# A change to a kernel

A Trainium2 kernel in raw Bass. Each change is traced through the code before it is run; then its result is given, and at the end why.

## The inputs

From the reference program:

~~~python
D_MODEL = 1024
BATCH = 1
SEQ = 128
DEPTH = 2
DEC_BATCH = 1
DEC_SEQ = 512
PAST_LEN = 128
GRID_W = 64
CHUNK = 128
D_MIX = D_MODEL
D_GMLP = D_MIX // 2
D_MLSTM = D_MIX - D_GMLP
H_GMLP = 4
H_MLSTM = 4
DH = D_MLSTM // H_MLSTM
CONV_K = 3
N_KEYS = 128
N_EXPERTS = N_KEYS * N_KEYS
PEER_HEADS = 8
PEER_TOPK = 16
D_KEY = 256
D_HALF = D_KEY // 2
N_GATES = 4 * H_MLSTM
D_IN = 2 * D_GMLP + 4 * D_MLSTM + N_GATES
SPLITS = [D_GMLP, 2 * D_GMLP, 2 * D_GMLP + 2 * D_MLSTM, 2 * D_GMLP + 3 * D_MLSTM, 2 * D_GMLP + 4 * D_MLSTM]
EPS = 1e-6
kernel_name = 'hybrid_gmlp_mlstm_peer_diffusion_step'
_drawn_inputs = setup_inputs
def setup_inputs(seed: int = 0) -> dict:
    key = jax.random.key(seed)
    ks = jax.random.split(key, 24)
    nrm = lambda k, shape, s: s * jax.random.normal(k, shape, jnp.float32)
    f_off = jnp.linspace(3.0, 6.0, H_MLSTM)
    z_off = jnp.zeros((H_MLSTM,), jnp.float32)
    gate_off = jnp.stack([z_off, f_off, z_off, f_off])
    return {
        'x_prompt': nrm(ks[0], (BATCH, SEQ, D_MODEL), 1.0),
        'x_sample': nrm(ks[1], (DEC_BATCH, DEC_SEQ, D_MODEL), 1.0),
        'state_C': nrm(ks[2], (DEC_BATCH, DEPTH, 2, H_MLSTM, DH, DH), DH ** -0.5),
        'state_n': nrm(ks[3], (DEC_BATCH, DEPTH, 2, H_MLSTM, DH), 1.0),
        'state_m': nrm(ks[4], (DEC_BATCH, DEPTH, 2, H_MLSTM), 0.5),
        'c': nrm(ks[5], (DEC_BATCH, D_MODEL), 1.0),
        'c_ctx': nrm(ks[6], (D_MODEL,), 1.0),
        'w_mod': nrm(ks[7], (DEPTH, D_MODEL, 6 * D_MODEL), 0.5 * D_MODEL ** -0.5),
        'b_mod': nrm(ks[8], (DEPTH, 6 * D_MODEL), 0.02),
        'w_in': nrm(ks[9], (DEPTH, D_MODEL, D_IN), D_MODEL ** -0.5),
        'b_gate': gate_off[None] + nrm(ks[10], (DEPTH, 4, H_MLSTM), 0.1),
        'conv_w': nrm(ks[11], (DEPTH, CONV_K, CONV_K, 2 * D_MLSTM), 0.3),
        'w_s': nrm(ks[12], (DEPTH, H_GMLP, CHUNK, CHUNK), CHUNK ** -0.5),
        'b_s': 1.0 + nrm(ks[13], (DEPTH, H_GMLP, CHUNK), 0.1),
        'mlstm_norm_w': 1.0 + nrm(ks[14], (DEPTH, D_MLSTM), 0.05),
        'w_out': nrm(ks[15], (DEPTH, D_MIX, D_MODEL), D_MIX ** -0.5),
        'peer_wq': nrm(ks[16], (DEPTH, D_MODEL, PEER_HEADS * D_KEY), D_MODEL ** -0.5),
        'peer_keys': nrm(ks[17], (DEPTH, PEER_HEADS, 2, N_KEYS, D_HALF), D_HALF ** -0.5),
        'peer_u': nrm(ks[18], (DEPTH, N_EXPERTS, D_MODEL), D_MODEL ** -0.5),
        'peer_v': nrm(ks[19], (DEPTH, N_EXPERTS, D_MODEL), 0.5),
        'final_norm_w': 1.0 + nrm(ks[20], (D_MODEL,), 0.05),
    }
def setup_inputs(seed=0):
    import zlib
    import numpy as np
    out = dict(_drawn_inputs(seed))
    spreads = {}
    factors = {'state_C': 4.438, 'state_n': 4.2, 'state_m': 6.365, 'mlstm_norm_w': 4.339}
    for name, (base, spread) in spreads.items():
        noise = np.random.default_rng([zlib.crc32(name.encode()), seed]).standard_normal(out[name].shape)
        drawn = base * np.exp(spread * noise) if base else spread * noise
        out[name] = __import__('jax').numpy.asarray(drawn.astype(out[name].dtype))
    for name, factor in factors.items():
        out[name] = (out[name] * factor).astype(out[name].dtype)
    return out
~~~

## The kernel

This version passes the check below. Parts that the changes do not touch are left out, as marked.

~~~python
from contextlib import ExitStack
import concourse.bass as bass
# ... lines 3 to 9 stand in the diff
P = 128
D = 1024
KD = D // P
SAMPLE_TILES = 4
TILES = SAMPLE_TILES + 1
CTX = TILES - 1
T = TILES * P
# ... lines 17 to 21 left out
R = 2 * HEADS
ROWS = 64
D_G = 512
D_IN = 2 * D_G + 4 * D_G + 4 * HEADS
N_KEYS = 128
N_EXPERTS = N_KEYS * N_KEYS
# ... lines 28 to 31 left out
DENSE = 3
ND = DENSE * P
# ... lines 34 to 39 stand in the diff
class Lane:
    def __init__(self, eng, own):
        self.eng, self.own, self.sent, self.settled = eng, own, {}, {}
    def do(self, ins, sem=None):
        sem = self.own if sem is None else sem
# ... lines 45 to 48 left out
        for name, (sem, n) in self.sent.items():
# ... lines 50 to 52 left out
def build(nc, io):
    ctx = ExitStack()
    cleared = []
    def sb(name, shape, dt=F32):
        return ctx.enter_context(nc.sbuf_tensor(name, shape, dt))
    def sem(name):
        s = ctx.enter_context(nc.semaphore(name))
        cleared.append(s)
        return s
    with ctx:
        x_res = sb("x_res", [P, TILES, D])
        y_nat = sb("y_nat", [P, TILES, D])
        big = sb("big", [P, 32000])
        gates_area = sb("gates_area", [P, 4480])
        kn_area = sb("kn_area", [P, 2560])
        ident = sb("ident", [P, P])
# ... lines 69 to 88 left out
        exp_base = sb("exp_base", [P, 1])
        spare = sb("spare", [P, 2])
        gate_dram = nc.dram_tensor("expert_gates", (N_KEYS, P, ND), F32, kind="Internal").ap()
        den = sb("den", [P, 2, HEADS])
        ps = ctx.enter_context(nc.psum_tensor("ps", [P, 8, 512], F32))
        def carve(area, at, *shape, dt=None):
            n = 1
            for s in shape:
                n *= s
            v = area[:, at:at + n]
            if dt is not None:
                v = v.bitcast(dt)
            if len(shape) == 2:
                return v.rearrange("p (a b) -> p a b", a=shape[0])
            if len(shape) == 3:
                return v.rearrange("p (a b c) -> p a b c", a=shape[0], b=shape[1])
            return v
        mrow = big[0:2, 21504:21504 + 2 * D].rearrange("p (a n) -> p a n", a=2)
        h_t = carve(big, 0, KD, T)
# ... lines 108 to 113 stand in the diff
        hm = vs
        p_w = carve(big, 5120 + 8192, R, T)
        kw = carve(big, 5120 + 8192 + R * T, 2, D_G)
        cn = carve(big, 5120, R, VA)
        hn = carve(big, 5120 + R * VA, HEADS, VA)
        k_n = carve(kn_area, 0, TILES, D_G)
        gate_b = carve(kn_area, 0, 2, D)
# ... lines 121 to 139 left out
        gate_s = carve(big, 5120, N_KEYS, P)
# ... lines 141 to 148 left out
        v_s = [big[:, 30720:31744], y_nat[:, 2, :]]
        u_s = [y_nat[:, n, :].rearrange("p (k e) -> p k e", e=P) for n in range(2)]
        g_s = [gates_area[:, 4096:4096 + ND], kn_area[:, 2048:2048 + ND]]
# ... lines 152 to 155 left out
        def pair(q):
            return ps[:, 2 * q:2 * q + 2, :].rearrange("p a b -> p (a b)")
# ... lines 158 to 162 left out
        with nc.Block() as block:
            @block.sync
            def _(sp):
                sp.dma_start(x_res[:, 0:SAMPLE_TILES, :], io["x_sample"].rearrange("a (t p) d -> p (a t) d", p=P)).then_inc(s_in, 16)
                sp.dma_start(x_res[:, CTX, :], io["x_prompt"].rearrange("a p d -> (a p) d")).then_inc(s_in, 16)
                sp.dma_start(cond_t[:, :, :], io["cond_t"]).then_inc(s_in, 16)
                sp.dma_start(bmod_t[:, :, :], io["bmod_t"]).then_inc(s_in, 16)
                sp.wait_ge(s_in, 64)
# ... lines 171 to 189 left out
            def _(act):
                act.wait_ge(s_in, 64)
                nc.scalar.activation(cond_t[:, :, :], cond_t[:, :, :], ACT.Silu).then_inc(s_cond, 1)
# ... lines 193 to 199 left out
        with nc.Block() as block:
            @block.sync
            def _(sp):
                for j in range(NB):
                    if j >= 2:
                        sp.wait_ge(s_wm_used, j - 1)
                    sp.dma_start(wq[j % 2], wmod[j // 6, j % 6]).then_inc(s_wm[j % 2], 16)
# ... lines 207 to 227 left out
            def _(act):
                for j in range(NB):
                    act.wait_ge(s_wm_used, j + 1)
                    if j >= 2:
                        act.wait_ge(s_mcol, j - 1)
                    act.activation(mrow[:, j % 2, :], ps[0:2, 2 * (j % 2):2 * (j % 2) + 2, :].rearrange("p a b -> p (a b)"),
                                   ACT.Copy).then_inc(s_mrow, 1)
            @block.vector
            def _(dve):
                for j in range(NB):
                    l, m = j // 6, j % 6
                    dve.wait_ge(s_mcol, j + 1)
                    dve.scalar_tensor_tensor(
                        out=mod_t[:, l, 8 * m:8 * m + 8, :],
                        in0=ps[:, 4 + j % 2, 0:16].rearrange("p (a b) -> p a b", b=2),
                        scalar=1.0 if m in (1, 4) else 0.0,
                        in1=bmod_t[:, l, 8 * m:8 * m + 8].unsqueeze(2).broadcast_to([P, 8, 2]),
                        op0=ALU.add, op1=ALU.add).then_inc(s_mod, 1)
        s_gu = [ctx.enter_context(nc.semaphore(f"u_row_{k}")) for k in range(USLOTS)]
        s_gv = [ctx.enter_context(nc.semaphore(f"v_row_{k}")) for k in range(VSLOTS)]
        with nc.Fori(0, DEPTH) as l:
            L = bass.ds(l, 1)
            def of(name, pattern):
                return io[name][L].rearrange(pattern)
            win = io["w_in"][L].rearrange("a (k p) n -> p (a k) n", p=P)
            s_w = [sem(f"w_{n}") for n in ("uv", "qk", "vo", "out", "q0", "q1")]
            with nc.Block() as block:
                @block.sync
                def _(sp):
# ... lines 257 to 261 left out
                    sp.dma_start(normw[:, :], of("mlstm_norm_w", "a n -> a n").broadcast_to([P, D_G])).then_inc(s_load, 16)
                    sp.dma_start(m0[:, :], of("state_m", "a p o -> (a p) o")).then_inc(s_load, 16)
                    sp.dma_start(w1, win[:, :, 2 * D_G:4 * D_G]).then_inc(s_w[1], 16)
                    sp.dma_start(w0, win[:, :, 0:2 * D_G]).then_inc(s_w[0], 16)
                    sp.wait_ge(s_load, 7 * 16)
                @block.vector
                def _(dve):
                    dve.tensor_copy(mod_l[:, :, :], mod_t[:, L, :, :].rearrange("p a b c -> p (a b) c")).then_inc(s_ml, 1)
            def norm_block(tag, sh, sc, natural):
# ... lines 271 to 277 left out
                s_back = sem(f"{tag}_back")
                s_nat = sem(f"{tag}_natural")
                ss, rs = stat[:, 0, 0:TILES], stat[:, 1, 0:TILES]
                with nc.Block() as block:
                    @block.vector
                    def _(dve):
# ... lines 284 to 295 left out
                        for k in range(KD):
                            dve.wait_ge(s_tr, k + 1)
                            lane.do(dve.tensor_scalar(h_t[:, k, NS:T], pair(k % 4)[:, NS:T], mod_l[:, 8 * sc + k, 1:2],
                                                      mod_l[:, 8 * sh + k, 1:2], ALU.mult, ALU.add), s_hc)
                    @block.scalar
                    def _(act):
                        act.wait_ge(s_ms, 1)
                        act.activation(ss, ss, ACT.Sqrt).then_inc(s_sq, 1)
                        for k in range(KD):
# ... lines 305 to 313 stand in the diff
                            if k == 0:
# ... lines 315 to 317 left out
                                pe.wait_ge(s_hc, k - 3)
# ... lines 319 to 334 stand in the diff
            s_qk = sem("qk_products")
# ... lines 336 to 340 left out
            s_uve = sem("uv_evacuated")
            s_neg = sem("gate_minus_abs")
            s_sp = sem("gate_softplus")
            s_aown = sem("proj_scalar_steps")
# ... lines 345 to 356 stand in the diff
                        for a, b in ((0, NS), (NS, T)):
                            for k in range(KD):
                                last = pe.matmul(pair(2 + g)[0:ROWS, a:b], wgate[:, k, g, :], h_t[:, k, a:b],
                                                 start=(k == 0), stop=(k == KD - 1))
                        last.then_inc(s_gmm, 1)
                    pe.wait_ge(s_w[1], 16)
                    for j in range(KD):
                        if j >= 2:
                            pe.wait_ge(s_convfree, j - 1)
                        for a, b in ((0, NS), (NS, T)):
                            for k in range(KD):
                                last = pe.matmul(pair(j % 2)[:, a:b], w1[:, k, j * P:(j + 1) * P], h_t[:, k, a:b],
                                                 start=(k == 0), stop=(k == KD - 1))
                        last.then_inc(s_qk, 1)
# ... lines 371 to 377 stand in the diff
                                else:
# ... lines 379 to 385 stand in the diff
                        if phase == 0:
# ... lines 387 to 389 left out
                def _(act):
# ... lines 391 to 394 left out
                    for j in range(KD):
                        act.wait_ge(s_conv, j + 1)
# ... lines 397 to 403 stand in the diff
                                if phase == 0 and half == 0:
# ... lines 405 to 415 stand in the diff
                    act.activation(g_em, g_em, ACT.Exp, scale=-1.0).then_inc(s_rowe, 1)
# ... lines 417 to 419 left out
                def _(pool):
                    pool.memset(v_a[:, :, :, DH:VA], 1.0).then_inc(s_ones, 1)
                    for j in range(HEADS, KD):
                        pool.wait_ge(s_silu, j + 1)
                        pool.tensor_scalar(qk_t[:, j, :], qk_t[:, j, :], float(DH) ** -0.5, None, ALU.mult).then_inc(s_kn, 1)
                @block.vector
                def _(dve):
# ... lines 427 to 435 left out
                    for j in range(KD):
                        src, dst = pair(j % 2), qk_t[:, j, :]
# ... lines 438 to 516 left out
            s_mix = sem("gmlp_products")
            s_ya = sem("gmlp_done")
# ... lines 519 to 526 stand in the diff
                def _(dve):
                    lane = Lane(dve, own2)
# ... lines 529 to 553 left out
                def _(act):
                    act.wait_ge(s_v2, 1)
                    act.activation(ms2, ms2, ACT.Sqrt).then_inc(s_r2, 1)
                    for c in range(TILES):
                        act.wait_ge(s_kt, c + 1)
                        act.activation(k_n[:, c, :], ps[:, c % 4 if c < 4 else 0, :], ACT.Copy).then_inc(s_ke, 1)
                @block.tensor
                def _(pe):
# ... lines 562 to 581 left out
                    for h in range(HEADS):
                        if h >= 2:
                            pe.wait_ge(s_ya, 2 * (h - 1))
                        for a, b in ((0, SAMPLE_TILES), (SAMPLE_TILES, TILES)):
# ... lines 586 to 592 stand in the diff
            s_e2 = sem("exponents_capped")
            s_e3 = sem("exponentials")
            s_p = sem("intra_weights")
            s_cl = sem("states_loaded")
            with nc.Block() as block:
                @block.sync
                def _(sp):
                    sp.dma_start(cn[:, :, 0:DH], of("state_C", "a r d e -> d (a r) e")).then_inc(s_cl, 16)
                    sp.dma_start(n_io[:, :], of("state_n", "a d r -> d (a r)")).then_inc(s_cl, 16)
                    sp.wait_ge(s_cl, 32)
# ... lines 603 to 618 left out
                def _(dve):
                    n = 0
                    for h in range(HEADS):
                        for d in range(2):
                            r = d * HEADS + h
                            dve.wait_ge(s_nm, n + d + 1)
                            dve.tensor_tensor(p_w[:, r, :].rearrange("p (c t) -> p c t", t=P),
                                              pair(1 + d)[:, 0:T].rearrange("p (c t) -> p c t", t=P),
                                              cols[:, 0, :, r:r + 1].broadcast_to([P, TILES, P]), ALU.add).then_inc(s_e1, 1)
                        dve.wait_ge(s_sc, h + 1)
                        for d in range(2):
                            r = d * HEADS + h
                            dve.wait_ge(s_e3, n + d + 1)
                            dve.tensor_tensor(p_w[:, r, :], pair(0)[:, 0:T], p_w[:, r, :], ALU.mult).then_inc(s_p, 1)
                        n += 2
                @block.gpsimd
                def _(pool):
                    for n in range(R):
                        h, d = n // 2, n % 2
                        pool.wait_ge(s_e1, n + 1)
                        v = p_w[:, d * HEADS + h, :].rearrange("p (c t) -> p c t", t=P)
                        pool.tensor_tensor(v, v, cap[:, d:d + 1, :].broadcast_to([P, TILES, P]), ALU.add).then_inc(s_e2, 1)
                @block.scalar
                def _(act):
                    for n in range(R):
                        h, d = n // 2, n % 2
                        act.wait_ge(s_e2, n + 1)
                        v = p_w[:, d * HEADS + h, :]
                        act.activation(v, v, ACT.Exp).then_inc(s_e3, 1)
# ... lines 648 to 658 stand in the diff
                    steps.append((d, i if d == 0 or i == CTX else SAMPLE_TILES - 1 - i))
            heads_of = lambda b: ps[:, b:b + 2, 0:2 * VA].rearrange("p a (h e) -> p a h e", e=VA)
            four = lambda ap: ap.rearrange("p (a h) e -> p a h e", a=2)
            with nc.Block() as block:
                @block.gpsimd
                def _(pool):
                    for n, (d, c) in enumerate(steps):
                        if n >= 2:
                            pool.wait_ge(s_mm, n - 1)
                        pool.tensor_tensor(kw[:, n % 2, :].rearrange("p (h e) -> p h e", e=DH),
                                           k_n[:, c, :].rearrange("p (h e) -> p h e", e=DH),
                                           cols[:, 3, c, d * HEADS:(d + 1) * HEADS].unsqueeze(2).broadcast_to([P, HEADS, DH]),
                                           ALU.mult).then_inc(s_kw, 1)
                @block.tensor
                def _(pe):
                    for n, (d, c) in enumerate(steps):
# ... lines 675 to 679 left out
                        for h in range(HEADS):
                            r = d * HEADS + h
                            b, e = h // 2, (h % 2) * VA
                            if c != CTX:
                                pe.matmul(ps[:, b, e:e + VA], qk_t[:, h, c * P:(c + 1) * P], cn[:, r, :], start=True, stop=True)
                            pe.matmul(ps[:, 2 + b, e:e + VA], p_w[:, r, c * P:(c + 1) * P], v_a[:, c, h, :], start=True, stop=True)
# ... lines 686 to 691 stand in the diff
                    lane.do(dve.memset(hm[:, :, :], 0.0))
                    lane.do(dve.tensor_copy(cn[:, :, DH], n_io[:, :]), s_n0)
                    hn4 = four(hn)
                    for n, (d, c) in enumerate(steps):
# ... lines 696 to 727 left out
                def _(sp):
                    sp.wait_ge(s_cn, len(steps))
                    for r in range(R):
                        sp.dma_start(io["new_C"][L].rearrange("a r d e -> (a r) d e")[r], cn[:, r, 0:DH]).then_inc(s_st, 16)
                    sp.dma_start(io["new_m"][L].rearrange("a r o -> (a r) o"), m_out[:, :]).then_inc(s_st, 16)
                    sp.wait_ge(s_nf, 1)
                    sp.dma_start(io["new_n"][L].rearrange("a d r -> (a d) r"), n_io[:, :]).then_inc(s_st, 16)
                    sp.wait_ge(s_st, 16 * (R + 2))
# ... lines 736 to 738 left out
            s_yb = sem("mixed_ready")
            s_tr5 = sem("mixed_transposed")
            s_te5 = sem("mixed_t_ready")
# ... lines 742 to 748 stand in the diff
                for cnd in range(2):
                    for k in range(KD):
                        last = pe.matmul(ps[:, 4 + 2 * cnd + k // 4, (k % 4) * P:(k % 4 + 1) * P],
                                         mod_l[:, 8 * m + k, cnd:cnd + 1].broadcast_to([P, P]), ident[:, :], start=True, stop=True)
                last.then_inc(done, 1)
            with nc.Block() as block:
                @block.sync
                def _(sp):
                    sp.dma_start(w0, io["w_out"][L].rearrange("a (k p) n -> p (a k) n", p=P)).then_inc(s_w[3], 16)
                    sp.dma_start(w1, io["peer_wq"][L].rearrange("a (k p) n -> p (a k) n", p=P)[:, :, D:2 * D]).then_inc(s_w[5], 16)
# ... lines 759 to 790 left out
                def _(act):
                    act.wait_ge(s_m5, 1)
                    act.activation(ms2, ms2, ACT.Sqrt).then_inc(s_r5, 1)
                    act.wait_ge(s_gb, 1)
                    act.activation(gate_b.rearrange("p a b -> p (a b)"), ps[:, 4:8, :].rearrange("p a b -> p (a b)"), ACT.Copy).then_inc(s_gbe, 1)
                    for k in range(KD):
                        act.wait_ge(s_tr5, k + 1)
                        act.activation(h_t[:, k, :], pair(k % 4)[:, 0:T], ACT.Copy).then_inc(s_te5, 1)
                @block.tensor
# ... lines 800 to 809 stand in the diff
                            last = pe.transpose(pair(k % 4)[:, t * P:(t + 1) * P], y_nat[:, t, k * P:(k + 1) * P], ident[:, :])
                        last.then_inc(s_tr5, 1)
                    pe.wait_ge(s_te5, KD)
                    pe.wait_ge(s_w[3], 16)
                    n = 0
                    for t in range(TILES):
                        for half in range(2):
                            if n >= 4:
                                pe.wait_ge(s_t5, n - 3)
                            for k in range(KD):
                                last = pe.matmul(ps[:, n % 4, :], h_t[:, k, t * P:(t + 1) * P],
                                                 w0[:, k, half * 512:(half + 1) * 512], start=(k == 0), stop=(k == KD - 1))
# ... lines 822 to 824 left out
            with nc.Block() as block:
                @block.sync
# ... lines 827 to 833 stand in the diff
            s_s = sem("key_scores")
            s_top = sem("key_scores_read")
# ... lines 836 to 839 left out
            with nc.Block() as block:
                @block.tensor
                def _(pe):
                    for g in range(2 * PH + 1):
                        if g < 2 * PH:
                            w = wq[g // PH]
                            if g % PH == 0:
                                pe.wait_ge(s_w[4 + g // PH], 16)
# ... lines 848 to 866 left out
                def _(act):
                    for g in range(2 * PH):
                        act.wait_ge(s_q, g + 1)
                        if g >= 2:
                            act.wait_ge(s_s, g - 1)
                        act.activation(q_ts[:, g % 2, :], pair(g % 2)[:, 0:T], ACT.Copy).then_inc(s_qe, 1)
                    act.wait_ge(s_b7, 1)
                    act.activation(exp_gate, gate_x, ACT.Exp).then_inc(s_e7, 1)
                @block.gpsimd
                def _(pool):
                    for h in range(PH):
                        for x, buf in enumerate((eq1, eq2)):
                            pool.wait_ge(s_eq, 2 * h + x + 1)
                            v = buf.rearrange("p t (a b) -> p t a b", b=TOPK)
                            pool.tensor_tensor(v, v, top_if[:, :, 2 * h + x, :].unsqueeze(2).broadcast_to([P, TILES, TOPK, TOPK]),
                                               ALU.mult).then_inc(s_pm, 1)
                @block.vector
                def _(dve):
                    lane = Lane(dve, own6)
                    every = range(TILES)
                    def keys(g):
                        dve.wait_ge(s_s, g + 1)
                        src = [pair(2 + g % 2)[:, t * P:(t + 1) * P] for t in every]
# ... lines 890 to 956 left out
                    lane.do(dve.tensor_reduce(sm, by_head(exp_gate), AX.X, ALU.add))
                    lane.settle()
                    lane.do(dve.reciprocal(sm, sm))
# ... lines 960 to 976 stand in the diff
            s_fe = sem("gates_evacuated")
# ... lines 978 to 984 stand in the diff
                    pool.iota(iota_k, pattern=[[1, N_KEYS]], base=0, channel_multiplier=0,
                              allow_small_or_imprecise_dtypes=True).then_inc(s_io, 1)
                    pool.wait_ge(s_io, 1)
                    for i in range(DENSE):
                        for g in range(P // OCT):
                            pool.wait_ge(s_f, 18 * i + g + 1)
                            pool.wait_ge(s_cc, 16 * i + g + 1)
                            for tt in range(OCT - POOL_HOT, OCT):
                                at = lambda q: choice_c[:, g % 2, q, tt:tt + 1]
                                pool.tensor_scalar(hot1[:, g % 2, tt, :], iota_k, at(0), at(2), ALU.is_equal, ALU.mult).then_inc(s_oh2, 1)
                @block.tensor
                def _(pe):
                    for i in range(DENSE):
                        if i:
                            pe.wait_ge(s_fe, 18 * i)
                        pe.transpose(ps[:, 7, 0:P], exp_i1[:, i, :], ident[:, :]).then_inc(s_f, 1)
                        pe.transpose(ps[:, 7, P:2 * P], exp_i2[:, i, :], ident[:, :]).then_inc(s_f, 1)
                        pe.transpose(ps[:, 7, 2 * P:3 * P], exp_gate[:, i, :], ident[:, :]).then_inc(s_ft, 1)
                        with pe.Fori(0, P // (2 * OCT)) as m:
                            for par in range(2):
                                g = 2 * m + par
                                pe.wait_ge(s_oh, (OCT - POOL_HOT + 1) * (16 * i + g + 1))
                                pe.wait_ge(s_oh2, POOL_HOT * (16 * i + g + 1))
                                pe.wait_ge(s_fe, 18 * i + g + 1)
                                for tt in range(OCT):
# ... lines 1010 to 1017 stand in the diff
                        with dve.Fori(0, P // (2 * OCT)) as m:
                            for par in range(2):
                                g = 2 * m + par
                                dve.wait_ge(s_f, 18 * i + g + 1)
                                dve.tensor_copy(choice_c[:, par, :, :], choice_t[:, :, bass.ds(OCT * g, OCT)]).then_inc(s_cc, 1)
# ... lines 1023 to 1026 left out
                                for tt in range(OCT - POOL_HOT):
                                    at = lambda q: choice_c[:, par, q, tt:tt + 1]
                                    dve.tensor_scalar(hot1[:, par, tt, :], iota_k, at(0), at(2), ALU.is_equal, ALU.mult).then_inc(s_oh, 1)
                @block.scalar
                def _(act):
                    for i in range(DENSE):
                        act.wait_ge(s_ft, i + 1)
                        if i:
# ... lines 1035 to 1057 stand in the diff
            s_g2 = sem("dense_products")
            s_dot = sem("dots_done")
            s_act = sem("gathered_gelus")
# ... lines 1061 to 1081 stand in the diff
                            g()
                            sp.wait_ge(s_g2, 2 * m + par + 3)
                            v()
                @block.tensor
                def _(pe):
                    def scores(par, u_count, free):
                        pe.wait_ge(s_us[par], u_count)
# ... lines 1089 to 1092 left out
                    def products(par, v_count, ready):
                        pe.wait_ge(s_vs[par], v_count)
# ... lines 1095 to 1115 left out
                def _(act):
                    for n in range(2):
                        act.activation(spare[:, n:n + 1], ident[:, n:n + 1], ACT.Copy).then_inc(s_ge, 1)
                    for i in range(len(GATHERED)):
                        with act.Fori(0, PH) as h:
                            u = h + i * PH
                            for jj in range(STEPS):
                                act.wait_ge(s_a, u * STEPS + jj + 1)
                                act.wait_ge(s_h, u * STEPS + jj + 1)
                                act.activation(gelu_s[jj % 2], ps[:, 6 + jj % 2, 0:ND], ACT.Gelu_apprx_tanh).then_inc(s_ge, 1)
# ... lines 1126 to 1129 left out
                def _(dve):
# ... lines 1131 to 1133 left out
                    for i, tile in enumerate(GATHERED):
                        dve.memset(acc, 0.0).then_inc(s_ax, 1)
                        with dve.Fori(0, PH) as h:
                            u = h + i * PH
                            for jj in range(STEPS):
                                j = u * STEPS + jj
                                dve.wait_ge(s_ge, j + 3)
                                dve.wait_ge(s_gs[jj % 2], 16 * (u * (STEPS // 2) + jj // 2 + 1))
                                dve.wait_ge(s_g2, j + 1)
                                dve.tensor_tensor(h_s[jj % 2], gelu_s[jj % 2], g_s[jj % 2], ALU.mult).then_inc(s_h, 1)
# ... lines 1144 to 1150 left out
                                if jj == STEPS // 2:
                                    dve.wait_ge(s_act, u + 1)
                                    dve.wait_ge(s_ax, i + 1 + u * TOPK)
                                    dve.tensor_tensor(wact, act_c, exp_gate[:, tile, bass.ds(h * TOPK, TOPK)], ALU.mult).then_inc(s_wa, 1)
                                    dve.wait_ge(s_wa, u + 1)
                                for k in range(4 * jj - 16, 4 * jj - 12):
                                    v = v_ring[:, k % VSLOTS, :]
                                    dve.wait_ge(s_gv[k % VSLOTS], 16 * (2 * (l * 16 + u) + k // VSLOTS + 1))
                                    dve.wait_ge(s_ax, i + 1 + u * TOPK + k)
                                    dve.scalar_tensor_tensor(out=acc, in0=v, scalar=wact[:, k:k + 1], in1=acc,
                                                             op0=ALU.mult, op1=ALU.add).then_inc(s_ax, 1)
# ... lines 1162 to 1166 left out
                    dve.wait_ge(s_g2, N_KEYS + 2)
# ... lines 1168 to 1173 left out
                def _(pool):
# ... lines 1175 to 1182 left out
                    def v_row(i, h, k):
                        n = (i * PH + h) * TOPK + k
                        if n >= VSLOTS:
                            before = n - VSLOTS
                            pool.wait_ge(s_ax, before // (PH * TOPK) + 1 + before + 1)
                        pool.indirect_dma_start(
                            out=v_ring[:, k % VSLOTS, :], out_offset=None, in_=io["peer_v"][:, :],
                            in_offset=bass.IndirectOffsetOnAxis(ap=exp_idx[:, GATHERED[i], h * TOPK + k:h * TOPK + k + 1], axis=0),
                        ).then_inc(s_gv[k % VSLOTS], 16)
                    heads = [(i, h) for i in range(len(GATHERED)) for h in range(PH)]
                    for k in range(TOPK):
                        u_row(0, 0, k)
                    for n, (i, h) in enumerate(heads):
                        for k in range(VSLOTS):
                            v_row(i, h, k)
                        for k in range(TOPK if n + 1 < len(heads) else 0):
# ... lines 1199 to 1209 stand in the diff
        s_r9 = sem("final_roots")
        s_y9 = sem("final_rows")
        s_out = sem("outputs_stored")
        fw = gates_area[:, 0:D]
        with nc.Block() as block:
            @block.sync
            def _(sp):
                sp.dma_start(fw, io["final_norm_w"].broadcast_to([P, D])).then_inc(s_fw, 16)
                for t in range(TILES):
                    sp.wait_ge(s_y9, t + 1)
                    dst = io["y_prompt"][0] if t == CTX else io["y_sample"][0, t * P:(t + 1) * P, :]
                    sp.dma_start(dst, y_nat[:, t, :]).then_inc(s_out, 16)
                sp.wait_ge(s_out, 16 * TILES)
            @block.scalar
            def _(act):
                act.wait_ge(s_m9, 1)
                act.activation(stat[:, 0, 0:TILES], stat[:, 0, 0:TILES], ACT.Sqrt).then_inc(s_r9, 1)
# ... lines 1227 to 1243 left out
def kernel(**inputs):
# ... lines 1245 to 1280 left out
    io = {k: nc.dram_tensor(f"in_{k}", v.shape, mybir.dt.from_np(v.dtype), kind="ExternalInput").ap() for k, v in arrays.items()}
    io.update({k: nc.dram_tensor(f"out_{k}", s, F32, kind="ExternalOutput").ap() for k, s in outs.items()})
# ... lines 1283 to 1287 left out
~~~

## The check

Each version is built for the chip and then run in the instruction-level simulator with its race detector on. The run must end, and the outputs must be finite and agree with the reference within bounds. A version can fail by a data race, a semaphore race, a deadlock, NaN or inf, wrong values, a read of memory that it has not written, or a refusal by the build. The simulator fills memory that was never written with NaN and refuses most reads of bytes that still belong to an earlier tile.

## Change 1, to the kernel above

~~~diff
--- before.py
+++ after.py
@@ -3,7 +3,6 @@
 from concourse import mybir
 F32 = mybir.dt.float32
 U32 = mybir.dt.uint32
-I32 = mybir.dt.int32
 ALU = mybir.AluOpType
 ACT = mybir.ActivationFunctionType
 AX = mybir.AxisListType
@@ -34,6 +33,7 @@
 GATHERED = (3, 4)
 USLOTS, VSLOTS = TOPK, 8
 OCT = 8
+FIRST_KEYS = 16
 POOL_HOT = 3
 STEPS = N_KEYS // (len(GATHERED) * PH)
 VA = DH + 1
@@ -108,6 +108,7 @@
         w0 = carve(big, 5120, KD, D)
         w1 = carve(big, 5120 + 8192, KD, D)
         wq = [w0, w1]
+        w_v, w_o = carve(big, 5120, KD, D_G), carve(big, 5120 + KD * D_G, KD, D_G)
         qk_t = carve(big, 21504, KD, T)
         v_a = carve(big, 26624, TILES, HEADS, VA)
         vs = carve(big, 29204, TILES, D_G)
@@ -305,9 +306,9 @@
                             act.wait_ge(s_tr, k + 1)
                             act.activation(h_t[:, k, 0:NS], pair(k % 4)[:, 0:NS], ACT.Identity,
                                            bias=mod_l[:, 8 * sh + k, 0:1], scale=mod_l[:, 8 * sc + k, 0:1]).then_inc(s_ht, 1)
-                        for t in range(TILES if natural else 0):
-                            act.wait_ge(s_back, t + 1)
-                            act.activation(y_nat[:, t, :], pair(t % 4), ACT.Copy).then_inc(s_nat, 1)
+                        for n, t in enumerate(natural):
+                            act.wait_ge(s_back, n + 1)
+                            act.activation(y_nat[:, t, :], pair(n), ACT.Copy).then_inc(s_nat, 1)
                     @block.tensor
                     def _(pe):
                         for k in range(KD):
@@ -319,16 +320,14 @@
                             for t in range(TILES):
                                 last = pe.transpose(pair(k % 4)[:, t * P:(t + 1) * P], y_nat[:, t, k * P:(k + 1) * P], ident[:, :])
                             last.then_inc(s_tr, 1)
-                        for t in range(TILES if natural else 0):
-                            if t == 0:
+                        for n, t in enumerate(natural):
+                            if n == 0:
                                 pe.wait_ge(s_ht, KD)
                                 pe.wait_ge(s_hc, KD)
-                            if t >= 4:
-                                pe.wait_ge(s_nat, t - 3)
                             for k in range(KD):
-                                last = pe.transpose(pair(t % 4)[:, k * P:(k + 1) * P], h_t[:, k, t * P:(t + 1) * P], ident[:, :])
+                                last = pe.transpose(pair(n)[:, k * P:(k + 1) * P], h_t[:, k, t * P:(t + 1) * P], ident[:, :])
                             last.then_inc(s_back, 1)
-            norm_block("norm1", 0, 1, False)
+            norm_block("norm1", 0, 1, ())
             own = sem("proj_vector_steps")
             s_gmm = sem("gate_products")
             s_ones = sem("v_ones_made")
@@ -345,12 +344,14 @@
             s_rowx = sem("gate_rows_ready")
             s_rowe = sem("gate_rows_exponentials")
             s_w0free = sem("uv_weights_used")
+            s_wo = sem("w_o")
             ig_ps, fg_ps = pair(2)[0:ROWS, 0:T], pair(3)[0:ROWS, 0:T]
             with nc.Block() as block:
                 @block.sync
                 def _(sp):
                     sp.wait_ge(s_w0free, 1)
-                    sp.dma_start(w0, win[:, :, 4 * D_G:6 * D_G]).then_inc(s_w[2], 16)
+                    sp.dma_start(w_v, win[:, :, 4 * D_G:5 * D_G]).then_inc(s_w[2], 16)
+                    sp.dma_start(w_o, win[:, :, 5 * D_G:6 * D_G]).then_inc(s_wo, 16)
                 @block.tensor
                 def _(pe):
                     for g in range(2):
@@ -371,7 +372,7 @@
                     n = 0
                     for phase in range(2):
                         pe.wait_ge(s_w[0] if phase == 0 else s_w[2], 16)
-                        for half in range(2):
+                        for half in range(2 - phase):
                             for t in range(TILES):
                                 if n < 4:
                                     pe.wait_ge(s_neg, 1)
@@ -379,7 +380,7 @@
                                     pe.wait_ge(s_uve, n - 3)
                                 for k in range(KD):
                                     last = pe.matmul(ps[:, 4 + n % 4, :], h_t[:, k, t * P:(t + 1) * P],
-                                                     w0[:, k, half * D_G:(half + 1) * D_G],
+                                                     w_v[:, k, :] if phase else w0[:, k, half * D_G:(half + 1) * D_G],
                                                      start=(k == 0), stop=(k == KD - 1))
                                 last.then_inc(s_uv, 1)
                                 n += 1
@@ -397,7 +398,7 @@
                         act.activation(qk_t[:, j, :], qk_t[:, j, :], ACT.Silu).then_inc(s_silu, 1)
                     n = 0
                     for phase in range(2):
-                        for half in range(2):
+                        for half in range(2 - phase):
                             for t in range(TILES):
                                 act.wait_ge(s_uv, n + 1)
                                 src = ps[:, 4 + n % 4, :]
@@ -405,11 +406,9 @@
                                     act.activation(y_nat[:, t, 0:D_G], src, ACT.Copy).then_inc(s_uve, 1)
                                 elif phase == 0:
                                     act.activation(vs[:, t, :], src, ACT.Copy).then_inc(s_uve, 1)
-                                elif half == 0:
+                                else:
                                     act.activation(v_a[:, t, :, 0:DH], src.rearrange("p (h d) -> p h d", d=DH),
                                                    ACT.Copy).then_inc(s_uve, 1)
-                                else:
-                                    act.activation(y_nat[:, t, D_G:D], src, ACT.Sigmoid).then_inc(s_uve, 1)
                                 n += 1
                     act.wait_ge(s_rowx, 1)
                     act.activation(g_wp, g_wp, ACT.Exp, scale=-1.0).then_inc(s_rowe, 1)
@@ -519,8 +518,6 @@
             s_ct = sem("gate_columns_transposed")
             s_kt = sem("k_transposed")
             s_ke = sem("k_natural")
-            s_colr = sem("gate_columns_read")
-            s_scr = sem("gmlp_squares")
             ms2, rs2 = stat[:, 2, 0:20], stat[:, 3, 0:20]
             with nc.Block() as block:
                 @block.vector
@@ -586,7 +583,6 @@
                             last = pe.matmul(pair(h % 2)[:, a * P:b * P], wst[:, h, :],
                                              vs[:, a:b, h * DH:(h + 1) * DH], start=True, stop=True)
                         last.then_inc(s_mix, 1)
-            own3 = sem("intra_vector_steps")
             s_sc = sem("scores")
             s_nm = sem("minus_m_spread")
             s_e1 = sem("exponents")
@@ -648,11 +644,12 @@
             own4 = sem("chain_vector_steps")
             s_kw = sem("k_weighted")
             s_mm = sem("chain_products")
-            s_hn = sem("chain_outputs_read")
             s_cn = sem("chain_state")
             s_n0 = sem("normaliser_placed")
             s_nf = sem("normaliser_taken")
             s_st = sem("states_stored")
+            s_og = sem("o_products")
+            s_oe = sem("o_gates_ready")
             steps = []
             for i in range(TILES):
                 for d in range(2):
@@ -686,6 +683,21 @@
                             last = pe.matmul(ps[:, 4 + b, e:e + VA], kw[:, n % 2, h * DH:(h + 1) * DH], v_a[:, c, h, :],
                                              start=True, stop=True)
                         last.then_inc(s_mm, 1)
+                        t = n // 2
+                        if n == 0:
+                            pe.wait_ge(s_wo, 16)
+                        if n % 2 == 0 and t >= 2:
+                            pe.wait_ge(s_oe, t - 1)
+                        for k in range(4 * (n % 2), 4 * (n % 2) + 4):
+                            last = pe.matmul(ps[:, 6 + t % 2, :], h_t[:, k, t * P:(t + 1) * P], w_o[:, k, :],
+                                             start=(k == 0), stop=(k == KD - 1))
+                        if n % 2:
+                            last.then_inc(s_og, 1)
+                @block.scalar
+                def _(act):
+                    for t in range(TILES):
+                        act.wait_ge(s_og, t + 1)
+                        act.activation(y_nat[:, t, D_G:D], ps[:, 6 + t % 2, :], ACT.Sigmoid).then_inc(s_oe, 1)
                 @block.vector
                 def _(dve):
                     lane = Lane(dve, own4)
@@ -742,7 +754,6 @@
             s_gb = sem("gate1_spread")
             s_gbe = sem("gate1_ready")
             s_o5 = sem("out_products")
-            s_x5 = sem("residual_added")
             s_t5 = sem("out_banks_read")
             tmp5 = carve(big, 21504, 2, 512)
             def spread_gate(pe, m, done):
@@ -800,10 +811,11 @@
                 def _(pe):
                     pe.wait_ge(s_m5, 1)
                     spread_gate(pe, 2, s_gb)
-                    pe.wait_ge(s_yb, 1)
                     for k in range(KD):
                         if k == 2:
                             pe.wait_ge(s_gbe, 1)
+                        if k == D_G // P:
+                            pe.wait_ge(s_yb, 1)
                         if k >= 4:
                             pe.wait_ge(s_te5, k - 3)
                         for t in range(TILES):
@@ -827,7 +839,7 @@
                 def _(sp):
                     sp.dma_start(w0, io["peer_wq"][L].rearrange("a (k p) n -> p (a k) n", p=P)[:, :, 0:D]).then_inc(s_w[4], 16)
                     sp.dma_start(keys_t, of("keys_t", "a p g k -> p (a g) k")).then_inc(s_key, 16)
-            norm_block("norm2", 3, 4, True)
+            norm_block("norm2", 3, 4, GATHERED)
             own6 = sem("topk_vector_steps")
             s_q = sem("queries")
             s_qe = sem("queries_copied")
@@ -960,17 +972,6 @@
                     lane.settle()
                     lane.do(dve.tensor_tensor(by_head(exp_gate), by_head(exp_gate), spread_k(sm.unsqueeze(2)), ALU.mult))
                     lane.settle()
-            s_gb2 = sem("gate2_spread")
-            s_gbe2 = sem("gate2_ready")
-            with nc.Block() as block:
-                @block.vector
-                def _(dve):
-                    dve.tensor_scalar(exp_base[:, :], exp_base[:, :], float(N_EXPERTS), None, ALU.add).then_inc(s_gbe2, 1)
-                    dve.wait_ge(s_gb2, 1)
-                    dve.tensor_copy(gate_b.rearrange("p a b -> p (a b)"), ps[:, 4:8, :].rearrange("p a b -> p (a b)")).then_inc(s_gbe2, 1)
-                @block.tensor
-                def _(pe):
-                    spread_gate(pe, 5, s_gb2)
             s_io = sem("key_row_made")
             s_f = sem("gates_formed")
             s_ft = sem("choices_transposed")
@@ -978,7 +979,19 @@
             s_cc = sem("choices_taken")
             s_oh = sem("one_hots")
             s_oh2 = sem("pool_one_hots")
-            s_gst = sem("gates_stored")
+            s_gst = [sem(f"gates_stored_{n}") for n in range(2)]
+            s_glast = sem("last_gates_stored")
+            s_gb2 = sem("gate2_spread")
+            s_gbe2 = sem("gate2_ready")
+            s_base = sem("expert_base_moved")
+            s_us = [sem(f"u_stream_{n}") for n in range(2)]
+            s_vs = [sem(f"v_stream_{n}") for n in range(2)]
+            s_gs = [sem(f"gate_stream_{n}") for n in range(2)]
+            def stream(sp, j, par):
+                e = bass.ds(l * N_KEYS + j, 1)
+                return (lambda: sp.dma_start(u_s[par], io["peer_ut"][e].rearrange("a p (k e) -> p (a k) e", e=P)).then_inc(s_us[par], 16),
+                        lambda: sp.dma_start(g_s[par], gate_dram[bass.ds(j, 1)].rearrange("a p t -> p (a t)")).then_inc(s_gs[par], 16),
+                        lambda: sp.dma_start(v_s[par], io["peer_v"].rearrange("(e p) d -> e p d", p=P)[e].rearrange("a p d -> p (a d)")).then_inc(s_vs[par], 16))
             with nc.Block() as block:
                 @block.gpsimd
                 def _(pool):
@@ -1010,8 +1023,10 @@
                                     last = pe.matmul(pair(par)[:, tt * P:(tt + 1) * P], hot2[:, par, tt, :], hot1[:, par, tt, :],
                                                      start=True, stop=True)
                                 last.then_inc(s_f, 1)
+                    spread_gate(pe, 5, s_gb2)
                 @block.vector
                 def _(dve):
+                    dve.tensor_scalar(exp_base[:, :], exp_base[:, :], float(N_EXPERTS), None, ALU.add).then_inc(s_base, 1)
                     dve.wait_ge(s_io, 1)
                     for i in range(DENSE):
                         dve.wait_ge(s_fe, 18 * i + 2)
@@ -1035,23 +1050,36 @@
                             act.wait_ge(s_cc, 16 * i)
                         act.activation(choice_t[:, 0:2, :], ps[:, 7, 0:2 * P].rearrange("p (a t) -> p a t", t=P), ACT.Copy).then_inc(s_fe, 1)
                         act.activation(choice_t[:, 2, :], ps[:, 7, 2 * P:3 * P], ACT.Copy).then_inc(s_fe, 1)
-                        if i:
-                            act.wait_ge(s_gst, 16 * i)
-                        with act.Fori(0, P // (2 * OCT)) as m:
-                            for par in range(2):
-                                g = 2 * m + par
-                                act.wait_ge(s_f, 18 * i + g + 3)
-                                act.activation(gate_s[:, :, bass.ds(OCT * g, OCT)],
-                                               pair(par).rearrange("p (t j) -> p j t", j=P), ACT.Copy).then_inc(s_fe, 1)
+                        for half in range(2):
+                            if i:
+                                act.wait_ge(s_gst[half], 16 * i)
+                            with act.Fori(4 * half, 4 * half + 4) as m:
+                                for par in range(2):
+                                    g = 2 * m + par
+                                    act.wait_ge(s_f, 18 * i + g + 3)
+                                    act.activation(gate_s[:, :, bass.ds(OCT * g, OCT)],
+                                                   pair(par).rearrange("p (t j) -> p j t", j=P), ACT.Copy).then_inc(s_fe, 1)
+                    act.wait_ge(s_gb2, 1)
+                    act.activation(gate_b.rearrange("p a b -> p (a b)"), ps[:, 4:8, :].rearrange("p a b -> p (a b)"), ACT.Copy).then_inc(s_gbe2, 1)
                 @block.sync
                 def _(sp):
+                    ahead = [stream(sp, par, par) for par in range(2)]
+                    for u, _, v in ahead:
+                        u()
+                        v()
                     for i in range(DENSE):
-                        sp.wait_ge(s_fe, 18 * (i + 1))
-                        sp.dma_start(gate_dram[:, :, i * P:(i + 1) * P].rearrange("j p t -> p j t"), gate_s).then_inc(s_gst, 16)
-                    sp.wait_ge(s_gst, 16 * DENSE)
-            s_us = [sem(f"u_stream_{n}") for n in range(2)]
-            s_vs = [sem(f"v_stream_{n}") for n in range(2)]
-            s_gs = [sem(f"gate_stream_{n}") for n in range(2)]
+                        for half in range(2):
+                            sp.wait_ge(s_fe, 18 * i + 2 + 8 * (half + 1))
+                            at = i * P + half * (P // 2)
+                            j0 = FIRST_KEYS if (i, half) == (DENSE - 1, 1) else N_KEYS
+                            for a, b, done in ((0, j0, s_gst[half]), (j0, N_KEYS, s_glast)):
+                                if a < b:
+                                    sp.dma_start(gate_dram[a:b, :, at:at + P // 2].rearrange("j p t -> p j t"),
+                                                 gate_s[:, a:b, half * (P // 2):(half + 1) * (P // 2)]).then_inc(done, 16)
+                    for half in range(2):
+                        sp.wait_ge(s_gst[half], 16 * DENSE)
+                    for _, g, _ in ahead:
+                        g()
             s_a = sem("dense_scores")
             s_ge = sem("dense_gelus")
             s_h = sem("dense_weights")
@@ -1061,21 +1089,13 @@
             s_wa = sem("gathered_weights")
             s_ax = sem("v_rows_added")
             own8 = sem("expert_vector_steps")
-            s_fin = sem("dense_finished")
             with nc.Block() as block:
                 @block.sync
                 def _(sp):
-                    def load(j, par):
-                        e = bass.ds(l * N_KEYS + j, 1)
-                        return (lambda: sp.dma_start(u_s[par], io["peer_ut"][e].rearrange("a p (k e) -> p (a k) e", e=P)).then_inc(s_us[par], 16),
-                                lambda: sp.dma_start(g_s[par], gate_dram[bass.ds(j, 1)].rearrange("a p t -> p (a t)")).then_inc(s_gs[par], 16),
-                                lambda: sp.dma_start(v_s[par], io["peer_v"].rearrange("(e p) d -> e p d", p=P)[e].rearrange("a p d -> p (a d)")).then_inc(s_vs[par], 16))
-                    for par in range(2):
-                        for go in load(par, par):
-                            go()
+                    sp.wait_ge(s_glast, 16)
                     with sp.Fori(0, N_KEYS // 2 - 1) as m:
                         for par in range(2):
-                            u, g, v = load(2 * m + 2 + par, par)
+                            u, g, v = stream(sp, 2 * m + 2 + par, par)
                             sp.wait_ge(s_a, 2 * m + par + 1)
                             u()
                             sp.wait_ge(s_h, 2 * m + par + 3)
@@ -1199,11 +1219,24 @@
                             u_row(*heads[n + 1], k)
                         for k in range(VSLOTS, TOPK):
                             v_row(i, h, k)
+            quarter = [cleared[n::4] for n in range(4)]
             with nc.Block() as block:
                 @block.gpsimd
                 def _(pool):
-                    for s in cleared:
+                    for s in quarter[0]:
                         pool.sem_clear(s)
+                @block.vector
+                def _(dve):
+                    for s in quarter[1]:
+                        dve.sem_clear(s)
+                @block.scalar
+                def _(act):
+                    for s in quarter[2]:
+                        act.sem_clear(s)
+                @block.sync
+                def _(sp):
+                    for s in quarter[3]:
+                        sp.sem_clear(s)
         own9 = sem("final_vector_steps")
         s_fw = sem("final_weight_loaded")
         s_m9 = sem("final_mean_squares")
~~~

### Trace

1. The hunks.
- `I32` and five unused-looking semaphores removed; `FIRST_KEYS = 16`.
- `w_v`, `w_o`: new views of `big` at 5120 and 5120 + 4096.
- `norm_block`: `natural` becomes a tile list, banks `pair(n)`; norm1 gets `()`, norm2 `GATHERED`.
- Projection block: the phase-1 load splits into `w_v` (`s_w[2]`) and `w_o` (`s_wo`); phase 1 runs one half; the Sigmoid branch goes.
- Chain block: new o-gate matmuls from `w_o` into banks 6 and 7, and a ScalarE Sigmoid into `y_nat[:, t, D_G:D]` (`s_og`, `s_oe`).
- Out block: the `s_yb` wait moves to k = 4.
- The gate2 block is dissolved into the gate-forming block; `s_gst` splits by half; `s_glast`, `s_base`; first u, v, g streams issued one block earlier.
- Semaphore clears spread over four engines.

2. Projection counts. Phase 0 has n = 0..9, phase 1 has n = 10..14, on both TensorE and ScalarE. n = 10 uses bank 6 after `s_uve >= 7`, the copy of n = 6 from bank 6. n = 14 waits for 11, bank 6 again, last read by n = 10. `w_v` is `big[5120:9216]`, `w_o` is `big[9216:13312]`, together the old `w0`; both loads follow `sp.wait_ge(s_w0free, 1)`. `w_v[:, k, :]` is 128 × 512 fp32, one bank of output. Any later wait on `s_uve` = 20 would stand in left-out lines.

3. Does `w_o` survive until the chain block? It is loaded in the projection block and first read three blocks later. `cn = carve(big, 5120, R, VA)` starts at 5120 and `hn = carve(big, 5120 + R * VA, HEADS, VA)` right after it. With HEADS = 4, R = 8, VA = 129: `cn` is 1032 words, 5120..6152; `hn` is 516 words, 6152..6668. Both end below 9216, so they overwrite only `w_v`, which is spent. `p_w` starts at 13312 and has 8 × 640 = 5120 words, to 18432; `kw` runs 18432..19456. `w_o` ends exactly at 13312. No printed view written in those blocks touches 9216..13312; views in lines 121 to 139 are left out. The next printed writer is the `w_out` load into `w0`, in the following block.

4. Is the `w_o` load complete before its read, and before others? `pe.wait_ge(s_wo, 16)` at n = 0 of the chain precedes the first matmul. `s_wo` has one DMA, so 16 means all landed. Its bytes are disjoint from the `cn` load. The `cn` load over `w_v` comes after TensorE waited `s_w[2]` and finished in an earlier block.

5. Does `h_t` still hold norm1's output in the chain block? `h_t` is `big[0:5120]`; the next printed writer is `act.activation(h_t[:, k, :], pair(k % 4)[:, 0:T], ACT.Copy)` in the out block, afterwards. Lines 529 to 553 and 603 to 618 are left out.

6. O-gate loop. `steps` has 10 entries, t = n // 2. n = 0: k = 0..3 into bank 6, start at k = 0. n = 1: k = 4..7, stop at 7, `s_og` = 1. n = 2, 3: bank 7, `s_og` = 2. n = 4: t = 2 waits `s_oe >= 1`, the Sigmoid read of bank 6. n = 8: t = 4 waits `s_oe >= 3`, the read of t = 2 from bank 6. Between the two halves of a group the chain matmuls with `start=True` write banks b, 2 + b, 4 + b with b in {0, 1}, that is 0..5. The Trainium skill, "PSUM — Partial Sum Buffer", states that a first matmul clears written-bits only in the bank of its output, so the open group in bank 6 or 7 keeps its bits. The Sigmoid of t = 0 reads bank 6 while TensorE writes bank 7: different banks. `y_nat[:, t, D_G:D]` is written here; its reader is in the out block's VectorE part, left out.

7. `s_yb` moved to k = `D_G // P` = 4. Transposes k = 0..3 read `y_nat` columns 0..511, the gMLP half, finished in the `s_mix`/`s_ya` block. They write `pair(0)`, `pair(1)` at once; `pair(2)` (banks 4, 5) follows `s_gbe`, which covers `pair(3)` too. k = 4 waits `s_yb` and `s_te5 >= 1`. Whether VectorE uses columns 0..511 as scratch in lines 759 to 790 is not printed.

8. norm2 with `GATHERED = (3, 4)`: n = 0, 1 write `pair(0)`, `pair(1)` after `s_ht >= 8` and `s_hc >= 8`, so all evacuations have ended; no bank is reused, so the `s_nat` wait is unneeded. `y_nat` tiles 0..2 were overwritten by `u_s` and `v_s[1]` at the start of the expert block already, so only 3 and 4 can be read there.

9. Moved `spread_gate(pe, 5, s_gb2)` writes banks 4..7. Bank 7 is read by the `choice_t` copies of i = 2, increments 37 and 38 of `s_fe`. TensorE's last trip, g = 15, waits `s_fe >= 36 + 16 = 52`, and only ScalarE increments `s_fe`, so those reads are over. ScalarE's last `gate_s` copies read banks 0..3. `gate_b` (`kn_area[0:2048]`) is written after `s_gb2`; `g_s[1]` is `kn_area[2048:2432]`, disjoint. Where `hot1`, `hot2`, `choice_t` lie is left out; the passing version kept `gate_b` live across this same block, so they cannot overlap it. The `exp_base` add keeps its place between the top-k block and the expert block.

10. Gate stores. `s_fe` after half 0 of i is 18i + 2 + 8, after half 1 18i + 18, matching the waits 10, 18, 28, 36, 46, 54. `Fori(0, 4)` gives g = 0..7, columns 0..63; `Fori(4, 8)` columns 64..127. ScalarE waits `s_gst[half] >= 16 * i` before rewriting a half; each half has one DMA in flight, since the next store needs copies behind that wait. For (2, 1): keys 0..16 go to `s_gst[1]`, reaching 48; keys 16..128 to `s_glast`. The g loads of keys 0, 1 follow both waits for 48; keys 2 and up follow `sp.wait_ge(s_glast, 16)`. Descriptors: 128 × 128 runs over 16 engines, 1024 each.

11. The `s_glast` store may still read `gate_s` (`big[5120:21504]`, keys 16..127, columns 64..127) when the expert block starts, and only SyncE waits for it. Does another engine write there? `v_ring`, the u ring, `gelu_s`, `h_s`, `acc` are carved in lines 141 to 155, left out. A ring inside that range, written by `pool.indirect_dma_start` with no wait on `s_glast`, would race; the printed lines do not show it.

12. Early streams. `u_s` is `y_nat` tiles 0, 1, `v_s` is `big[30720:31744]` and tile 2; none is a printed operand of the gate-forming block. `g_s[0]` (`gates_area[4096:4480]`) loads after `s_fe >= 54`, when all one-hot work has been consumed. Counts on `s_us`, `s_vs`, `s_gs` are unchanged: 16 each before the loop.

13. Clears. `cleared[n::4]` partitions the list; the block holds no waits or increments, and every new semaphore goes through `sem`. Net count rises by a few against six removed. `s_glast`, `s_wo` are waited to their full value before the clear.

14. Weighing. No printed line shows a certain fault: counts, banks and ranges of the o-gate move close in steps 3 to 6. The riskiest new accesses are the `w_o` read three blocks after its load, closed by `pe.wait_ge(s_wo, 16)` and the `cn`/`hn` end at 6668, and the `s_glast` store crossing a block edge, ordered for `gate_dram` by `sp.wait_ge(s_glast, 16)` but open on the SBUF side, where the carves are unprinted. A data race there is the likeliest failure; on the printed lines the forecast is a pass.

Verdict before the run: it passes the check (chance of passing: 62 in 100).

### Result

The version failed with a data race.

~~~text
RaceCondition: Single-core race (core 0)
WRITE(big) without proper synchronization with prior op READ(big) that updates last_gates_stored to 16, but this WRITE only waited on last_gates_stored >= 0. Both are SDMA packets (numbered per (queue, engine) ring, over the whole run, in the order their producers registered them): prior is packets on HWDGE queue of SP (qSPDynamicHW) engines 0,1,2,3,4,5,6,7,8,9,10,11,12,13,14,15 (#53 on engine 0); current is packets on SWDGE queue 0 (qPoolDynamic) engines 0,1,2,3,4,5,6,7,8,9,10,11,12,13,14,15 (#2 on engine 0): different DMA queues, and nothing but a waited semaphore orders packets across queue [cut]
Prior Instruction I-4773 :  SP DMACopy out=[dt.float32@expert_gates_set+786752:[[384, 128], [49152, 112], [1, 64]]] in=[dt.float32@big_set+7232:[[32000, 128], [128, 112], [1, 64]]] queue=qSPDynamicHW mode=Copy oob_is_err=True cce_op=AluOpType.bypass single_packet=False ant_dge_precooked=True  update:S[last_gates_stored]+=16
Current Instruction I-5558 :  PL DMACopy out=[dt.float32@big_set+7168:[[32000, 128], [1, 1024]]] in=[dt.float32@in_peer_u_set:[[1024, 32768], [1, 1024]], dt.uint32@gates_area_set+386:[[4480, 128], [1, 1]], R[Pool_last_index_5556]] queue=qPoolDynamic mode=Copy oob_is_err=True cce_op=AluOpType.bypass single_packet=False ant_dge_precooked=False  update:S[u_row_2]+=16
~~~

## Trying a fix

Step 11 found this fault. The prior store reads `big` from 7232 = 5120 + 16 × 128 + 64; the Pool gather for `u_row_2` writes 1024 words from 7168. Pool needs `s_glast` before `k == 2`; slots 0 and 1 likely hold keys 0 to 15, already waited for through `s_gst`.

~~~diff
--- before.py
+++ after.py
@@ -1212,4 +1212,6 @@
                     heads = [(i, h) for i in range(len(GATHERED)) for h in range(PH)]
                     for k in range(TOPK):
+                        if k == FIRST_KEYS * P // D:
+                            pool.wait_ge(s_glast, 16)
                         u_row(0, 0, k)
                     for n, (i, h) in enumerate(heads):
~~~

`FIRST_KEYS * P // D` is 2, so the gather into slot 2 and all later Pool gathers follow the full count of the only `s_glast` store. That store was issued a block earlier, so the wait can end, and no count changes. Slots 0 and 1 stay clear if the ring starts at 5120, which 7168 for slot 2 supports. Remaining risk: another unprinted writer into that range, or a fault of the second layer that this one hid. Chance of passing: 87 in 100.

The patched version passed the check.

The pass confirms the order that `pool.wait_ge(s_glast, 16)` supplies; the patched version was not run on a chip. The patch cures the fault: Pool gathers from slot 2 on follow the store's read. They give up their overlap with that store. Leaving slots 0 and 1 ahead of the wait rests on the unprinted ring carve, which 7168 for slot 2 fits. The wait could also stand before the first `u_row`.

## Why change 1 failed

Across DMA queues, only a waited semaphore orders packets, as the message states. SyncE's own wait on `s_glast` does not order Pool's first gathers. The original kernel was protected by `sp.wait_ge(s_gst, 16 * DENSE)` inside the gate block, which held that block open until every gate store had landed.

A chip could give wrong values (not run): the Trainium skill, "DMA: Bandwidth & Descriptors", states that nothing orders DMAs across the 16 engines, so `peer_u` rows could be stored as gates.

The trace in hindsight. Step 11 named the kind of access that raced; the ring's carve is left out, which is no fault of the trace. Step 14 went wrong in weighing: it called the access "open on the SBUF side" and still forecast a pass. Printed sizes spoke against that. `gate_s` takes 16384 of the 32000 words of `big`, and `h_t` takes 5120, leaving 10496. With `USLOTS, VSLOTS = TOPK, 8` and rows of 1024 words, the rings need 24576. The printed areas could hardly hold them without the `gate_s` range.

Step 13 is right about "six removed": `s_colr`, `s_scr`, `own3`, `s_hn`, `s_x5`, `s_fin`. Its "Net count rises by a few" is false: the diff adds six as well (`s_wo`, `s_og`, `s_oe`, a second `s_gst`, `s_glast`, `s_base`), so the count is unchanged. Step 1's "five" should be six.

To carry over. When a change removes the end-of-block wait on a DMA, list the later accesses that conflict with the bytes it reads or writes. Check that each is ordered after a wait for that DMA's full count, on its own engine or on another engine whose wait it follows. Where a carve is unprinted, add up the buffer sizes to see whether overlap can be avoided at all.
